# A change to a kernel

A Trainium2 kernel in raw Bass. Each change is traced through the code before it is run; then its result is given, and at the end why.

## The inputs

From the reference program:

~~~python
D_MODEL = 2048
BATCH = 1
SEQ = 256
DEPTH = 1
EPS = 1e-6
ROPE_THETA = 10000.0
Q_BLOCK = 128
MLA_HEADS = 8
MLA_Q_RANK = 768
MLA_KV_RANK = 512
MLA_NOPE = 128
MLA_ROPE = 64
MLA_V = 128
MLA_QK = MLA_NOPE + MLA_ROPE
DIFF_HEADS = 8
DIFF_HD = 64
DIFF_VD = 2 * DIFF_HD
PEER_HEADS = 8
PEER_NKEYS = 128
PEER_EXPERTS = PEER_NKEYS * PEER_NKEYS
PEER_QDIM = 256
PEER_HALF = PEER_QDIM // 2
PEER_TOPK = 16
PEER_CHUNK = 128
OFF_CQ = 0
OFF_CKV = OFF_CQ + MLA_Q_RANK
OFF_KR = OFF_CKV + MLA_KV_RANK
OFF_DQ = OFF_KR + MLA_ROPE
OFF_DK = OFF_DQ + DIFF_HEADS * 2 * DIFF_HD
OFF_DV = OFF_DK + DIFF_HEADS * 2 * DIFF_HD
OFF_GATE = OFF_DV + DIFF_HEADS * DIFF_VD
IN_COLS = OFF_GATE + 2 * D_MODEL
DEPTH_2 = 2
RET_HEADS = 4
RET_HEAD_DIM = D_MODEL // 2 // RET_HEADS
RET_WIDTH = RET_HEADS * RET_HEAD_DIM
CONV_WIDTH = D_MODEL - RET_WIDTH
CONV_K = 3
RET_CHUNK = 128
EVEN_IN = 4 * RET_WIDTH + 4 * CONV_WIDTH
ATTN_HEAD_DIM = 64
ATTN_Q_HEADS = D_MODEL // ATTN_HEAD_DIM
WINDOW = 128
def setup_inputs(seed=0):
    out = dict(first_inputs(seed))
    for name, value in second_inputs(seed + 1).items():
        if name != "x":
            out[name + "_2"] = value
    return out
def setup_inputs(seed=0):
    import zlib
    import numpy as np
    out = dict(_drawn_inputs(seed))
    spreads = {}
    factors = {'b_gate': 4.206,
     'g_cq': 5.305,
     'g_ckv': 3.95,
     'od_norm_w_2': 8.0,
     'od_q_norm_w_2': 8.0,
     'od_k_norm_w_2': 8.0,
     'od_sinks_2': 56.242}
    for name, (base, spread) in spreads.items():
        noise = np.random.default_rng([zlib.crc32(name.encode()), seed]).standard_normal(out[name].shape)
        drawn = base * np.exp(spread * noise) if base else spread * noise
        out[name] = __import__('jax').numpy.asarray(drawn.astype(out[name].dtype))
    for name, factor in factors.items():
        out[name] = (out[name] * factor).astype(out[name].dtype)
    return out
~~~

## The kernel

This version passes the check below. Parts that the changes do not touch are left out, as marked.

~~~python
from contextlib import ExitStack
import concourse.bass as bass
from concourse import mybir
import numpy as np
P = 128
T = 256
D = 2048
F32, F32R, U32 = mybir.dt.float32, mybir.dt.float32r, mybir.dt.uint32
ALU, ACT, AX = mybir.AluOpType, mybir.ActivationFunctionType, mybir.AxisListType
EPS = 1e-6
RAW_SLOTS = 4
DEEP_FROM = {4: 4, 5: 5, 6: 72, 7: 73}
# ... lines 13 to 19 left out
QR, KVR = 768, 512
MLA_SCALE = float(NOPE + ROPE) ** -0.5
DIFF_SCALE = float(64) ** -0.5
LAMBDA_INIT = 0.2
NKEYS, TOPK = 128, 16
H_PEER = 8
RH, RD = 4, 256
AH, AKV, AD = 32, 4, 64
STREAM = [("w_narrow", 8), ("w_att", 64), ("w_gate", 64), ("w_uq", 9), ("w_ukv", 8), ("w_ob", 16), ("w_oa", 16),
          ("w_out", 32), ("w_qp", 32), ("w_u", 256), ("w_v", 256), ("w_ein", 128), ("w_eout", 32),
          ("w_oin", 72), ("w_oout", 32)]
FIRST = {}
_n = 0
for _name, _count in STREAM:
    FIRST[_name] = _n
    _n += _count
N_BLOCKS = _n
GEMMS = {"w_narrow": (1, 8), "w_att": (8, 8), "w_gate": (8, 8), "w_uq": (3, 3), "w_ukv": (4, 2), "w_oa": (4, 4),
         "w_ob": (4, 4), "w_out": (4, 8), "w_qp": (4, 8), "w_ein": (16, 8), "w_eout": (4, 8), "w_oin": (9, 8),
         "w_oout": (4, 8)}
N_EXPERT_TILES = 128
DENSE, TAIL = 192, 64
TAIL_STEPS = H_PEER * TOPK // 2
TAIL_PARTS = 2 * TAIL_STEPS
TAIL_BATCH, TAIL_AHEAD = 8, 12
TAIL_FIRST = 6
ROW_FROM = {3: 28, 4: 29, 5: 30, 6: 31}
ROW_TILE = 23
X2_FROM = 76
EARLY_GROUPS, EARLY_SLOTS = 20, 5
EARLY_TILE = N_EXPERT_TILES - EARLY_GROUPS
V_ORDER = [252, 254, 253, 255]
ROW_SLOTS = 3
N_CELLS = 128 * 128 * DENSE
EVEN_ORDER = [0, 1, 2, 3, 4, 5, 10, 11, 12, 13, 8, 9, 14, 15, 6, 7]
ROUTE_TILES = 88
ROUTE_PAIR, ROUTE_NEXT, ROUTE_ASK = 33, 50, 27
def route_slot(g, step):
    if g == 0:
        return 17 + step
    return 51 + ROUTE_NEXT * (g - 1) + step * (ROUTE_NEXT - 2) // ROUTE_PAIR
GATE_GROUP, GATE_SLOTS = 4, 8
def tail_tile(m):
    return TAIL_FIRST + m * (N_EXPERT_TILES - 2 - TAIL_FIRST) // TAIL_PARTS
def row_slots():
    last = {s: -1 for s in range(ROW_SLOTS)}
    slots, uses, before = [], [], []
    count = [0] * (ROW_SLOTS + len(ROW_FROM))
    for m in range(TAIL_PARTS):
        last.update({n: -1 for n, first in ROW_FROM.items() if first == m})
        s = min(last, key=lambda n: last[n])
        count[s] += 1
        slots.append(s)
        uses.append(count[s])
        before.append(last[s])
        last[s] = m
# ... lines 76 to 81 stand in the diff
HOME_QP = [4, 5, 6, 7, 0, 1, 2, 3]
QP_BANKS = [(0, 1, 6, 7), (2, 3, 4, 5)]
LATE = {"merged": {2: 6, 3: 7}, "h2": {1: 6, 2: 7}, "even": {3: 2, 4: 3}, "h4": {1: 6, 2: 7}, "o3": {3: 6, 4: 7}}
def raw_slots():
    last = {s: None for s in range(RAW_SLOTS)}
    order, slots, uses, before = None, [], [], []
    count = [0] * (RAW_SLOTS + len(DEEP_FROM))
    for g in range(N_BLOCKS):
        v = g - FIRST["w_v"]
        if v < 0:
            s = g % RAW_SLOTS
        elif v < 2 * N_EXPERT_TILES:
            last.update({n: None for n, first in DEEP_FROM.items() if first == v})
            s = min(last, key=lambda n: -1 if last[n] is None else last[n])
        else:
            order = order or sorted(range(RAW_SLOTS), key=lambda n: last[n])
            s = order[(g - FIRST["w_ein"]) % RAW_SLOTS]
        count[s] += 1
        slots.append(s)
        uses.append(count[s])
        before.append(last[s])
        last[s] = g
    return slots, uses, before
RAW_SLOT, RAW_USE, RAW_LAST = raw_slots()
def home(name, q):
    return HOME[name][q] if name in HOME else q
def qp_tile(k):
    return 2 * HOME_QP[k // 2] + k % 2
FIRST_CHUNK = {}
_n = 0
for _name, _ in STREAM:
    FIRST_CHUNK[_name] = _n
    _n += GEMMS[_name][0] if _name in GEMMS else (N_EXPERT_TILES if _name == "w_u" else 0)
class Count:
    def __init__(self):
        self.n = 0
    def next(self, k=1):
        self.n += k
        return self.n
def build(nc, a, out, x2_dram, gates_dram):
    with ExitStack() as ctx:
        def sb(name, cols, dt=F32):
            return ctx.enter_context(nc.sbuf_tensor(name, [P, cols], dt))
        def sem(name):
            return ctx.enter_context(nc.semaphore(name))
        u_low_t = [sb(f"u_low{s}", T) for s in range(2)]
        rstd_row = sb("rstd_row", T)
        iota = sb("iota", P)
        gain = sb("gain", 80)
        iota16 = sb("iota16", 16)
        raw = [sb(f"raw{s}", BLOCK) for s in range(RAW_SLOTS)]
        hi = [sb(f"hi{s}", BLOCK, F32R) for s in range(SPLIT_SLOTS)]
        lo = [sb(f"lo{s}", BLOCK, F32R) for s in range(SPLIT_SLOTS)]
        w_t = [sb(f"w_both{s}", 2 * T, F32R) for s in range(2)]
        w_hi = [v[:, 0:DENSE] for v in w_t]
        w_lo = [v[:, T:T + DENSE] for v in w_t]
# ... lines 138 to 274 left out
        bank = [ctx.enter_context(nc.psum_tensor(f"bank{b}", [P, 512], F32)) for b in range(8)]
# ... lines 276 to 279 left out
        x3_in = sem("x3_in")
# ... lines 281 to 288 left out
        turn_out = sem("turn_out")
# ... lines 290 to 324 left out
        shifted = sem("shifted")
        tail_part = sem("tail_part")
# ... lines 327 to 346 left out
        def _(sp):
# ... lines 348 to 390 left out
            for name, n in STREAM:
# ... lines 392 to 411 left out
                if name == "w_ein":
# ... lines 413 to 435 left out
        def _(gp):
# ... lines 437 to 536 left out
            gp.wait_ge(block_used, 2 * FIRST["w_ein"])
            row("g_final", G_FINAL, 7)
            gp.wait_ge(x3_in, 8)
# ... lines 540 to 581 left out
        TURNS = {
# ... lines 583 to 593 left out
            "h3": [cols(X3, k) for k in range(16)],
# ... lines 595 to 606 left out
        def _(pe):
# ... lines 608 to 653 left out
            def feeder(name, wait, lead=LEAD):
                todo = list(enumerate(pairs(name)))
                def feed(q):
                    while todo and todo[0][0] < q + lead:
                        j, pair = todo.pop(0)
                        wait(j)
                        turn_pair(pair)
                return feed
# ... lines 662 to 751 left out
            gemm_chunk("w_narrow", 0, None, 0, width=320, first_wait=turned_from(turns.n), feed=feeder("h1", x_there, 2))
# ... lines 753 to 882 left out
                g = FIRST_CHUNK["w_u"] + j
                if i is None and j < 2:
                    pe.wait_ge(qpt_out, 4 * 3)
                else:
                    pe.wait_ge(added, j - 1 if i is None else i * 4 + (j - 1))
                for q in range(2):
                    b = FIRST["w_u"] + 2 * j + q
                    h_, l_ = hi[b % 2], lo[b % 2]
                    for half in range(2):
                        there = 2 * b + half + 1
                        tiles = range(4 * half, 4 * half + 4)
                        pe.wait_ge(hi_ready, there if i is None else i * 16 + there)
                        for kk in tiles:
                            high_by_tokens(bank[6 + g % 2], h_, slice(kk * P, kk * P + P), 8 * q + kk, 8 * q + kk == 0)
                        pe.wait_ge(lo_ready, there if i is None else i * 16 + there)
                        for kk in tiles:
                            mm = low_by_tokens(bank[6 + g % 2], l_, slice(kk * P, kk * P + P), 8 * q + kk,
                                               8 * q + kk == 15)
                        mm.then_inc(block_used, 1)
                    if i is None:
                        beside_qp(32 + 2 * j + q)
            for j in range(ROUTE_TILES):
                expert_u(j, None)
            with pe.Fori(0, (N_EXPERT_TILES - ROUTE_TILES) // 4) as i:
                for j in range(4):
                    expert_u(ROUTE_TILES + j, i)
            def expert_v(j, q, b, i, first, last):
                if q == 0:
                    pe.wait_ge(wlo_ready, j + 1 if i is None else i * 2 + (j + 1))
                h_, l_ = hi[b % 2], lo[b % 2]
                w_first = [w_hi[j % 2][:, 0:P], w_lo[j % 2][:, 0:P]]
                w_rest = w_rest_both[j % 2]
                acc = [[bank[4 * t + 2 * q + n][:, :] for t in range(2)] for n in range(2)]
                s = [slice(n * W, n * W + W) for n in range(2)]
                there = 2 * b if i is None else i * 8 + 2 * b
                for n in range(2):
                    pe.wait_ge(hi_ready, there + n + 1)
                    if first and q == 1 and n == 0:
                        pe.wait_ge(added, N_EXPERT_TILES)
                    pe.matmul(acc[n][0], w_first[0], h_[:, s[n]], start=first, stop=False)
                    pe.matmul(acc[n][0], w_first[1], h_[:, s[n]], start=False, stop=False)
                    pe.matmul(acc[n][1], w_rest, h_[:, s[n]], start=first, stop=False)
                pe.wait_ge(lo_ready, there + 2)
                for n in range(2):
                    pe.matmul(acc[n][0], w_first[0], l_[:, s[n]], start=False, stop=last)
                    pe.matmul(acc[n][1], w_rest, l_[:, s[n]], start=False, stop=last).then_inc(block_used, 1)
            pe.wait_ge(score_out, 8)
            for j in range(2):
                for q in range(2):
                    expert_v(j, q, FIRST["w_v"] + 2 * j + q, None, j == 0, False)
            with pe.Fori(1, N_EXPERT_TILES // 2 - 1) as i:
                for j in range(2):
                    for q in range(2):
                        expert_v(j, q, FIRST["w_v"] + 2 * j + q, i, False, False)
            for k in range(4):
                j, q = divmod(V_ORDER[k], 2)
# ... lines 939 to 945 stand in the diff
                else:
                    pe.wait_ge(turn_out, turns.n)
                for o, k0, q0, n in ((0, 0, 0, 256), (256, 128, 128, 128)):
                    for j in range(2):
                        mm = pe.matmul(bank[4 + h % 2][:, o:o + n], T2[:, 8 + 2 * h + j, k0:k0 + 128],
                                       T2[:, 2 * h + j, q0:q0 + n], start=j == 0, stop=j == 1)
                mm.then_inc(ret_mm, 1)
            def ret_values(h):
                pe.wait_ge(ret_s, h + 1)
                if h >= 2:
                    pe.wait_ge(ret_out, h - 1)
                s, dst = ST[h % 2], bank[6 + h % 2]
                v = [P2[:, t, 2048 + h * RD:2048 + (h + 1) * RD] for t in range(2)]
                pe.matmul(dst[:, 0:256], s[:, 0:128], v[0], start=True, stop=True)
                pe.matmul(dst[:, 256:512], s[:, 128:256], v[0], start=True, stop=False)
                pe.matmul(dst[:, 256:512], s[:, 256:384], v[1], start=False, stop=True).then_inc(ret_o, 1)
            def beside_ein(slot):
                if slot in (13, 40, 70):
                    pe.wait_ge(tm_ready, ready.next())
                if 13 <= slot < 21:
                    turn_pair(pairs("ret")[slot - 13])
                if 23 <= slot < 33 and slot % 2 == 1:
                    h = (slot - 23) // 2
                    if h < RH:
                        ret_scores(h)
                    if h >= 1:
                        ret_values(h - 1)
                if 40 <= slot < 44:
                    turn_pair(pairs("conv_z")[slot - 40])
                if 70 <= slot < 74:
                    turn_pair(pairs("conv_g")[slot - 70])
                if slot == 78:
                    pe.wait_ge(tm_ready, ready.next())
# ... lines 979 to 985 stand in the diff
                    pe.wait_ge(tm_ready, ready.next())
            def even_parts(q):
                if q < 4:
                    pe.wait_ge(conv_lo, q + 1)
                else:
                    pe.wait_ge(turn_out, first_even + q - 3)
            def x4_there(j):
                pe.wait_ge(chunk_out, FIRST_CHUNK["w_eout"] + j // 2 + 1)
            def beside_eout(slot):
                if 24 <= slot < 30:
                    x4_there(slot - 24)
                    turn_pair(pairs("h4")[slot - 24])
            gemm("w_eout", tail=4, beside=beside_eout, first_wait=even_parts, feed=late_feeder("even", even_there))
            first_h4 = turns.n - 6
            scores, turn_probs, values = attention_steps(2)
            qk_turns = Count()
            def turn_qk(pair):
                n = qk_turns.next()
                if n > 1:
                    pe.wait_ge(qk_taken, n - 1)
                for k, tile in enumerate(pair):
                    for t in range(2):
                        mm = pe.transpose(bank[7][:, k * T + t * P:k * T + t * P + P], tile[t], ident[:, :])
                mm.then_inc(qk_turned, 1)
            def beside_oin(slot):
                if slot in (16, 17):
                    if slot == 16:
                        pe.wait_ge(tm_ready, ready.next())
                    turn_qk(pairs("swa")[8 + slot - 16])
                g, part = divmod(slot - 16, 8)
                if 0 <= g < AKV and part in (4, 5):
                    if part == 4:
                        pe.wait_ge(tm_ready, ready.next())
                    turn_qk(pairs("swa")[2 * g + part - 4])
                u = slot - 23
                if 0 <= u < AH:
                    if u % 8 == 0:
                        pe.wait_ge(qk_taken, 2 + 2 * (u // 8 + 1))
                    scores(u)
                if 0 <= u - 3 < AH:
                    turn_probs(u - 3)
                if 0 <= u - 5 < AH:
                    values(u - 5)
                if 65 <= slot < 71:
                    if slot % 2 == 1:
                        pe.wait_ge(tm_ready, ready.next())
                    turn_pair(pairs("o3")[slot - 65])
            gemm("w_oin", tail=9, beside=beside_oin, first_wait=turned_from(first_h4), feed=late_feeder("h4", x4_there))
            first_o3 = turns.n - 6
            def o3_there(j):
                if j == 6:
                    pe.wait_ge(tm_ready, ready.next())
            gemm("w_oout", first_wait=turned_from(first_o3), feed=late_feeder("o3", o3_there))
        @block.scalar
        def _(act):
            steps = Count()
# ... lines 1042 to 1087 left out
            def gain_pair(name, g, j):
                n = turns.next()
                act.wait_ge(turned, n)
                for e in range(2):
                    k = 2 * home(name, j) + e
                    ins = act.activation(xt_hi[:, k], bank[4 + n % 2][:, e * T:e * T + T], ACT.Copy,
                                         scale=gain[:, g + 2 * j + e:g + 2 * j + e + 1])
                ins.then_inc(turn_hi, 1)
# ... lines 1096 to 1101 left out
            def whole(give, lead=LEAD):
                def feed(q):
                    for j in range(0 if q < 0 else min(8, lead + q), min(8, lead + q + 1)):
                        give(j)
                return feed
# ... lines 1107 to 1184 left out
            gemm("w_narrow", feed=whole(lambda j: gain_pair("w_narrow", G_H1, j), 2))
# ... lines 1186 to 1242 left out
            def beside_out(slot):
                if slot in (9, 17, 25):
                    square_x2(slot // 8 - 1)
                if 25 <= slot < 31:
                    gain_pair("w_out", G_H2, slot - 25)
# ... lines 1248 to 1266 left out
            gemm("w_qp", tail=4, beside=beside_qp, feed=late("h2", lambda j: gain_pair("w_out", G_H2, j)))
# ... lines 1268 to 1276 left out
            tail_tiles = gates_dram.rearrange("a p c -> (a p c)")[N_CELLS:N_CELLS + 128 * 128 * TAIL]\
                .rearrange("(p j t) -> p j t", p=P, j=N_EXPERT_TILES)
            def gelu(j, i=None):
                k = j // 2
                if i is None:
                    if k >= 2:
                        act.wait_ge(tail_saved[k % 2], 16 * (k // 2))
                    act.wait_ge(added, j + 1)
                    dst = gall_cols[:, j * DENSE:(j + 1) * DENSE]
                else:
                    act.wait_ge(tail_saved[k % 2], i * 16 + 16 * (k // 2))
                    act.wait_ge(added, i * 4 + (j + 1))
                    dst = gall_cols[:, bass.ds(i * (4 * DENSE) + j * DENSE, DENSE)]
                act.activation(STAGE[k % 2][:, j % 2], u_low[j % 2][:, DENSE:T], ACT.Gelu_apprx_tanh)
                act.activation(dst, u_low[j % 2][:, 0:DENSE], ACT.Gelu_apprx_tanh).then_inc(chunk_out, 1)
            def save_tail(k, i=None):
                act.wait_ge(chunk_out, FIRST_CHUNK["w_u"] + (2 * k + 2 if i is None else i * 4 + (2 * k + 2)))
                dst = tail_tiles[:, 2 * k:2 * k + 2] if i is None else tail_tiles[:, bass.ds(i * 4 + 2 * k, 2)]
                act.dma_start(dst, STAGE[k % 2]).then_inc(tail_saved[k % 2], 16)
            def tile_u(j, i=None):
                b = FIRST["w_u"] + 1 + 2 * j
                split(b, i, 8)
                if j % 2 == 1 and (i is not None or j > 1):
                    save_tail((j - 3) // 2, i)
                if i is None:
                    beside_qp(32 + 2 * j)
                if i is not None or j > 0:
                    take_low(j - 1, i)
                split(b + 1, i, 8)
                if i is None:
                    beside_qp(32 + 2 * j + 1)
                if i is not None or j > 0:
                    gelu(j - 1, i)
            for j in range(ROUTE_TILES):
                tile_u(j)
            with act.Fori(0, (N_EXPERT_TILES - ROUTE_TILES) // 4) as i:
                for j in range(4):
                    tile_u(ROUTE_TILES + j, i)
            def high_weights(j):
                if j >= 2:
                    act.wait_ge(block_used, 2 * (FIRST["w_v"] + 2 * (j - 1)))
                act.wait_ge(gated, j // GATE_GROUP + 1)
                act.activation(w_hi[j % 2], GALL[:, j], ACT.Copy).then_inc(whi_ready, 1)
                act.activation(w_rest_hi[j % 2], GALL[:, j, P:DENSE], ACT.Copy).then_inc(whi_ready, 1)
            def shift_rest(n):
                s = slice(n * W, n * W + W)
                act.activation(SHIFTED[0:TAIL, s], bank[4 + n][TAIL:P, :], ACT.Copy).then_inc(shifted, 1)
            def split_v(j):
                b = FIRST["w_v"] + 2 * j + 1
                if j == N_EXPERT_TILES - 2:
                    high_weights(j + 1)
                split(b)
                if j < N_EXPERT_TILES - 2:
                    high_weights(j + 1)
                if j == N_EXPERT_TILES - 1:
                    act.wait_ge(block_used, 2 * (FIRST["w_ein"] - 2))
# ... lines 1333 to 1340 stand in the diff
                if j == N_EXPERT_TILES - 1:
                    act.wait_ge(rows_used, TAIL_PARTS)
                    act.activation(SHIFTED[TAIL:P], ACC[0:TAIL], ACT.Copy).then_inc(shifted, 1)
                split_v(j)
            def silu(v, n):
                act.wait_ge(chunk_out, n + 1)
                act.activation(v, v, ACT.Silu).then_inc(act_out, 1)
            def beside_ein(slot):
                if slot == 36:
                    group_root(ss2[:, 0:8], root[:, 0:8], RD)
                if slot in (65, 66):
                    silu(P2[:, slot - 65, 7168:8192], FIRST_CHUNK["w_ein"] + 13)
                if slot == 75:
                    silu(P2[:, :, 3072:3584], FIRST_CHUNK["w_ein"] + 14)
                if slot == 73:
                    for pair in pairs("ret") + pairs("conv_z") + pairs("conv_g"):
                        turns.next()
                if 73 <= slot < 77:
                    j = slot - 73
                    act.wait_ge(conv_ready, 2 * j + 2)
                    act.wait_ge(block_used, 2 * (FIRST["w_ein"] + 120 + j + 1))
                    act.activation(xt_hi[:, 2 * j:2 * j + 2], T2[:, 8 + 2 * j:10 + 2 * j], ACT.Copy).then_inc(conv_hi, 1)
                if slot == 79:
                    plain_pair("w_eout", 4)
            def head_ein(slot):
                if slot in (0, 1):
                    shift_rest(2 + slot)
                if 2 <= slot < 10:
                    n, t = divmod(slot - 2, 2)
                    act.wait_ge(x3_in, max(2 * n + 2, 4))
                    square(X3[:, t, n * W:n * W + W], JUNK_E[:, t, 0:W], ssq[:, 4 * t + n:4 * t + n + 1])
                if slot == 11:
                    group_root(ss[:, 0:2], root[:, 0:2], D)
                if slot in (15, 16):
                    if slot == 15:
                        act.wait_ge(act_in, gives.next())
                    square(X3[:, slot - 15], JUNK_E[:, slot - 15], ssq[:, slot - 7:slot - 6])
# ... lines 1378 to 1384 stand in the diff
                if q == 0:
                    silu(P2[:, :, 3584:4096], FIRST_CHUNK["w_ein"] + 15)
                if q in LATE["even"]:
                    plain_pair("w_eout", 4 + LATE["even"][q])
            def square_x4(c):
                act.wait_ge(chunk_out, FIRST_CHUNK["w_eout"] + c + 1)
                for t in range(2):
                    square(X3[:, t, c * W:c * W + W], JUNK3[:, t], ssq[:, 4 * t + c:4 * t + c + 1])
            def beside_eout(slot):
                if slot in (9, 17, 25):
                    square_x4(slot // 8 - 1)
                if 25 <= slot < 31:
                    gain_pair("w_oin", G_H4, slot - 25)
            gemm("w_eout", tail=4, beside=beside_eout, feed=feed_even)
            exp, take = attention_steps(2)
            def beside_oin(slot):
                if 0 <= slot - 27 < AH:
                    take(slot - 27)
                if 0 <= slot - 25 < AH:
                    exp(slot - 25)
                if slot == 1:
                    square_x4(3)
                if slot == 4:
                    group_root(ss[:, 0:2], root[:, 0:2], D)
                if slot == 8:
                    act.wait_ge(chunk_out, FIRST_CHUNK["w_oin"] + 1)
                    for t in range(2):
                        act.activation(SQ3[:, t, 0:256], P3[:, t, 2048:2304], ACT.Square).then_inc(sq_ready, 1)
                if slot == 10:
                    group_root(ss3[:, :, 32:36], rt3[:, :, 32:36], AD)
                g, part = divmod(slot - 16, 8)
                if 0 <= g < AKV and part == 0:
                    act.wait_ge(chunk_out, FIRST_CHUNK["w_oin"] + g + 2)
                    for t in range(2):
                        act.activation(SQ3[:, t], P3[:, t, 512 * g:512 * g + 512], ACT.Square).then_inc(sq_ready, 1)
                if 0 <= g < AKV and part == 2:
                    group_root(ss3[:, :, 8 * g:8 * g + 8], rt3[:, :, 8 * g:8 * g + 8], AD)
                if slot in (61, 62, 66):
                    c = {61: 5, 62: 6, 66: 7}[slot]
                    silu(P3[:, :, 512 * c:512 * c + 512], FIRST_CHUNK["w_oin"] + c)
                if 66 <= slot < 72:
                    plain_pair("w_oout", slot - 66)
            gemm("w_oin", tail=9, beside=beside_oin, feed=late("h4", lambda j: gain_pair("w_oin", G_H4, j)))
            def feed_o3(q):
                if q == 0:
                    silu(P3[:, :, 4096:4608], FIRST_CHUNK["w_oin"] + 8)
                if q in LATE["o3"]:
                    plain_pair("w_oout", LATE["o3"][q])
            gemm("w_oout", feed=feed_o3)
            act.wait_ge(last_out, 2)
            act.dma_start(out[P:2 * P, 3 * W:4 * W], X3[:, 1, 3 * W:4 * W]).then_inc(out_saved, 16)
        @block.vector
        def _(dve):
            steps = Count()
            turns = Count()
            roots = Count()
# ... lines 1441 to 1502 left out
            def gain_pair(name, g, j):
                n = turns.next()
                dve.wait_ge(turn_hi, n_hi.next())
                for e in range(2):
                    k = 2 * home(name, j) + e
                    ins = dve.scalar_tensor_tensor(out=xt_lo[:, k], in0=bank[4 + n % 2][:, e * T:e * T + T],
                                                   scalar=gain[:, g + 2 * j + e:g + 2 * j + e + 1],
                                                   in1=xt_hi[:, k].bitcast(F32), op0=ALU.mult, op1=ALU.subtract)
                ins.then_inc(turn_out, 1)
            def whole(give, lead=LEAD):
                def feed(q):
                    for j in range(0 if q < 0 else min(8, lead + q), min(8, lead + q + 1)):
                        give(j)
                return feed
# ... lines 1517 to 1627 left out
            gemm("w_narrow", lambda c, i, t, acc: dve.tensor_copy(CQV[:, t, 512:832], acc[:, 0:320]),
                 feed=whole(lambda j: gain_pair("w_narrow", G_H1, j), 2))
            def head_att(slot):
                if slot == 2:
                    dve.wait_ge(gains_turned, 2)
                    done(dve.tensor_copy(gain[:, 16:80], bank[7][:, 0:64]))
                    done(dve.tensor_tensor(gain[:, G_E:G_E + 16], gain[:, G_E:G_E + 16], gain[:, G_F:G_F + 16], ALU.mult))
# ... lines 1635 to 1807 left out
            def beside_out(slot):
                if 25 <= slot < 31:
                    gain_pair("w_out", G_H2, slot - 25)
# ... lines 1811 to 1964 left out
            for slot in range(32):
                split(FIRST["w_qp"] + 1 + slot)
                if slot in LATE["h2"]:
                    gain_pair("w_out", G_H2, LATE["h2"][slot])
# ... lines 1969 to 1981 left out
                    add_u(b // 2 - 1)
                beside_qp(32 + b)
                beside_route(32 + b)
            with dve.Fori(0, (EARLY_TILE - ROUTE_TILES) // 4) as i:
                for n in range(8):
                    split(FIRST["w_u"] + 1 + 2 * ROUTE_TILES + n, i, 8)
                    if n % 2 == 0:
                        add_u(ROUTE_TILES - 1 + n // 2, i)
            for j in range(EARLY_TILE, N_EXPERT_TILES):
                split(FIRST["w_u"] + 1 + 2 * j)
                add_u(j - 1)
                split(FIRST["w_u"] + 2 + 2 * j)
                gate(j - EARLY_TILE)
            def low_weights(j):
                dve.wait_ge(whi_ready, 2 * j + 2)
                dve.tensor_tensor(w_lo[j % 2], GALL[:, j], w_hi[j % 2].bitcast(F32), ALU.subtract)\
                   .then_inc(wlo_ready, 1)
            def weigh(k):
                dve.wait_ge(elems_in[k], 16 * TAIL_BATCH)
                c = slice(k * TAIL_BATCH, (k + 1) * TAIL_BATCH)
                dve.tensor_tensor(TAIL_W[:, c], TAIL_W[:, c], TAIL_A[:, c], ALU.mult).then_inc(weighed, 1)
            def add_rows(m):
                i, part = divmod(m, 2)
                if m % (2 * TAIL_BATCH) == 0:
                    weigh(i // TAIL_BATCH)
                    dve.wait_ge(weighed, i // TAIL_BATCH + 1)
                if m == 0:
                    dve.wait_ge(acc_zeroed, 1)
                    dve.wait_ge(acc_in, 16)
                if m >= 2:
                    dve.wait_ge(rows_used, m - 1)
                dve.wait_ge(rows_in[ROW_SLOT[m]], 16 * ROW_USE[m])
                s = ACC[:, part * BLOCK:part * BLOCK + BLOCK]
                dve.scalar_tensor_tensor(out=s, in0=ROWS[ROW_SLOT[m]], scalar=TAIL_W[:, i:i + 1], in1=s,
                                         op0=ALU.mult, op1=ALU.add).then_inc(rows_used, 1)
            low_weights(0)
            add_u(N_EXPERT_TILES - 1)
            def add_first(n):
                s = slice(n * W, n * W + W)
                dve.tensor_tensor(X3[:, 0, s], bank[n][:, :], H2[:, 0, s], ALU.add).then_inc(x3_in, 1)
            def add_rest(n):
                s = slice(n * W, n * W + W)
                if n == 0:
                    dve.wait_ge(shifted, 1)
                dve.tensor_tensor(ACC[0:TAIL, s], bank[4 + n][0:TAIL, :], H2[0:TAIL, 1, s], ALU.add).then_inc(tail_part, 1)
            def add_shifted(n):
                s = slice(n * W, n * W + W)
                dve.wait_ge(shifted, n + 2)
                dve.wait_ge(tail_part, n + 1)
                dve.tensor_tensor(X3[:, 1, s], ACC[:, s], SHIFTED[:, s], ALU.add).then_inc(x3_in, 1)
            m = 0
            for j in range(N_EXPERT_TILES):
                b = FIRST["w_v"] + 2 * j + 1
                if j == N_EXPERT_TILES - 2:
                    low_weights(j + 1)
                if j == N_EXPERT_TILES - 1:
# ... lines 2038 to 2045 stand in the diff
                n = j // GATE_GROUP + 1
                if j % GATE_GROUP == 1 and EARLY_GROUPS <= n < N_EXPERT_TILES // GATE_GROUP:
                    gate(n)
                if j == N_EXPERT_TILES - 1:
                    add_shifted(0)
                    add_rest(1)
                    add_shifted(1)
                split(b + 1, parts=1 if j + 1 < N_EXPERT_TILES else 2)
                while m < TAIL_PARTS and tail_tile(m) <= j:
                    add_rows(m)
                    m += 1
            def ret_take(h):
                dve.wait_ge(ret_o, h + 1)
                for t in range(2):
                    ins = dve.tensor_copy(O2[:, t, h * RD:(h + 1) * RD], bank[6 + h % 2][:, t * RD:(t + 1) * RD])
                ins.then_inc(ret_out, 1)
            sq2 = SCR2[:, 0:2048].rearrange("p (n d) -> p n d", n=8)
            o8 = O2.rearrange("p t (h d) -> p (t h) d", h=4)
            def beside_ein(slot):
                if slot == 0:
                    dve.wait_ge(chunk_out, FIRST_CHUNK["w_ein"] + 6)
                    dve.wait_ge(side[6], SIDE_N[6])
                if slot < 12:
                    t, part = divmod(slot, 6)
                    q = heads(P2[:, t, 0:2048], 8)
                    h = RD // 2
                    c = COS2[:, t].unsqueeze(1).to_broadcast([P, 8, h])
                    s = SIN2[:, t].unsqueeze(1).to_broadcast([P, 8, h])
                    if part == 0:
                        dve.tensor_tensor(sq2[:, :, 0:h], q[:, :, h:RD], s, ALU.mult)
                    if part == 1:
                        done(dve.tensor_tensor(sq2[:, :, h:RD], q[:, :, 0:h], s, ALU.mult))
                    if part == 2:
                        dve.tensor_tensor(q[:, :, 0:h], q[:, :, 0:h], c, ALU.mult)
                    if part == 3:
                        done(dve.tensor_tensor(q[:, :, h:RD], q[:, :, h:RD], c, ALU.mult))
                    if part == 4:
                        dve.tensor_tensor(q[:, :, 0:h], q[:, :, 0:h], sq2[:, :, 0:h], ALU.subtract)
                    if part == 5:
                        done(dve.tensor_tensor(q[:, :, h:RD], q[:, :, h:RD], sq2[:, :, h:RD], ALU.add))
                if slot == 12:
                    ready()
                if 14 <= slot < 22:
                    turn_take("ret", T2, slot - 14)
                if 24 <= slot < 32 and slot % 2 == 0:
                    h = (slot - 24) // 2
                    dve.wait_ge(ret_mm, h + 1)
                    if h >= 2:
                        dve.wait_ge(ret_o, h - 1)
                    dve.scalar_tensor_tensor(out=ST[h % 2], in0=bank[4 + h % 2][:, 0:384], scalar=float(RD) ** -0.5,
                                             in1=DECAY[:, h], op0=ALU.mult, op1=ALU.mult).then_inc(ret_s, 1)
                if 26 <= slot < 34 and slot % 2 == 0:
                    ret_take((slot - 26) // 2)
                if slot == 33:
                    dve.wait_ge(ret_out, RH)
                    done(dve.tensor_tensor(sq2, o8, o8, ALU.mult))
# ... lines 2102 to 2110 left out
                if slot in (36, 38):
                    t = slot // 2 - 18
                    dve.wait_ge(chunk_out, FIRST_CHUNK["w_ein"] + 10)
# ... lines 2114 to 2138 left out
                    dve.wait_ge(act_out, gives.next())
                    done(mul(P2[:, slot - 67, 4096:5120], P2[:, slot - 67, 7168:8192]))
                if slot == 69:
                    ready()
                if 71 <= slot < 75:
                    n = turns.next()
                    j = slot - 71
                    dve.wait_ge(turned, n)
                    for e in range(2):
                        k = 2 * j + e
                        ins = dve.tensor_tensor(T2[:, 8 + k], T2[:, k], bank[4 + n % 2][:, e * T:e * T + T], ALU.mult)
                        ins.then_inc(conv_ready, 1)
                    dve.wait_ge(conv_ready, 2 * j + 2)
                    dve.sem_inc(turn_out, 1)
                if 74 <= slot < 78:
                    j = slot - 74
                    dve.wait_ge(conv_hi, j + 1)
                    dve.tensor_tensor(xt_lo[:, 2 * j:2 * j + 2], T2[:, 8 + 2 * j:10 + 2 * j],
                                      xt_hi[:, 2 * j:2 * j + 2].bitcast(F32), ALU.subtract).then_inc(conv_lo, 1)
                if slot == 77:
                    dve.wait_ge(act_out, gives.next())
                    done(mul(O2[:, :, 0:512], P2[:, :, 3072:3584]))
                    ready()
                if slot == 79:
                    plain_pair("w_eout", 4)
            def head_ein(slot):
                if slot == 0:
                    dve.wait_ge(block_used, 2 * FIRST["w_ein"])
                if slot in (0, 1):
                    add_first(2 + slot)
                    add_rest(2 + slot)
                    add_shifted(2 + slot)
                if slot == 10:
                    sum_squares(2 + 8 + 8)
                    dve.wait_ge(side[7], SIDE_N[7])
                if 10 <= slot < 14:
                    t, half = divmod(slot - 10, 2)
                    v = X3[:, t, 1024 * half:1024 * half + 1024]
                    done(mul(v, G_FINAL[:, 1024 * half:1024 * half + 1024]))
                if slot == 13:
                    root_to(rs_f)
                    dve.sem_inc(act_in, 1)
                if slot == 18:
                    dve.wait_ge(squared, 2 + 8 + 8 + 2)
                    done(dve.tensor_tensor(ss[:, 0:2], ssq[:, 8:10], rs_f, ALU.mult))
                    done(dve.tensor_tensor(ss[:, 0:2], ss[:, 0:2], rs_f, ALU.mult))
                    dve.sem_inc(norm_in, 1)
                if slot == 21:
                    root_to(rs_e)
                    done(dve.tensor_tensor(rs_e, rs_e, rs_f, ALU.mult))
                if slot in (21, 22):
                    t = slot - 21
                    v = P2[:, t, 0:1024]
                    done(dve.tensor_scalar(v, v, rs_e[:, t:t + 1], None, ALU.mult))
            def take_ein(c, i, t, acc):
                dst = P2[:, t, span(EVEN_ORDER[c], None)] if i is None else P2[:, t, span(c, i)]
                if c < 2 and i is None:
# ... lines 2196 to 2202 stand in the diff
                if q == 1:
                    dve.wait_ge(act_out, gives.next())
                    done(mul(O2[:, :, 512:1024], P2[:, :, 3584:4096]))
                    ready()
                    dve.sem_inc(region_free, 1)
                if q in LATE["even"]:
                    plain_pair("w_eout", 4 + LATE["even"][q])
            add_x3 = lambda c, i, t, acc: dve.tensor_tensor(X3[:, t, span(c, i)], acc[:, :], X3[:, t, span(c, i)],
                                                            ALU.add)
            def beside_eout(slot):
                if 25 <= slot < 31:
                    gain_pair("w_oin", G_H4, slot - 25)
            gemm("w_eout", lambda c, i, t, acc: dve.scalar_tensor_tensor(
                out=X3[:, t, span(c, i)], in0=X3[:, t, span(c, i)], scalar=rs_f[:, t:t + 1], in1=acc[:, :],
                op0=ALU.mult, op1=ALU.add), tail=4, beside=beside_eout,
                feed=feed_even)
            mask, take = attention_steps(2)
            qk_turns = Count()
            norm3 = float(AD) ** -0.5
            def take_qk(j):
                n = qk_turns.next()
                dve.wait_ge(qk_turned, n)
                if j >= 8:
                    g = 2 * (j - 8)
                    k = bank[7][:, :].rearrange("p (g t) -> p g t", g=2)
                    dve.tensor_copy(KZ3[0:64, g:g + 2, 0], k[0:64])
                    dve.tensor_copy(KZ3[64:128, g:g + 2, 1], k[64:128]).then_inc(qk_taken, 1)
                    return
                dve.tensor_copy(T3[:, 2 * j:2 * j + 2].rearrange("p a b -> p (a b)"), bank[7][:, :]).then_inc(qk_taken, 1)
            def turned_half(v, rot, sin, n):
                dve.tensor_tensor(rot[:, :, 0:32], v[:, :, 32:64], sin[:, 0:32].unsqueeze(1).to_broadcast([P, n, 32]),
                                  ALU.mult)
                return dve.tensor_tensor(rot[:, :, 32:64], v[:, :, 0:32],
                                         sin[:, 32:64].unsqueeze(1).to_broadcast([P, n, 32]), ALU.mult)
            def beside_oin(slot):
                if 0 <= slot - 24 < AH:
                    mask(slot - 24)
                if 0 <= slot - 29 < AH:
                    take(slot - 29)
                if slot == 3:
                    sum_squares(2 + 8 + 8 + 2 + 8)
                if slot == 6:
                    root_to(rs_h4)
                if slot == 4:
                    dve.wait_ge(side[9], SIDE_N[9])
                    for g64, cos, sin in ((QN, COSQ, SINQ), (KN, COSK, SINK)):
                        g2 = g64.unsqueeze(1)
                        dve.tensor_tensor(cos, COS3, g2.to_broadcast([P, 2, 64]), ALU.mult)
                        dve.tensor_tensor(sin[:, :, 0:32], SIN3[:, :, 0:32], g2[:, :, 32:64].to_broadcast([P, 2, 32]),
                                          ALU.mult)
                        ins = dve.tensor_tensor(sin[:, :, 32:64], SIN3[:, :, 32:64],
                                                g2[:, :, 0:32].to_broadcast([P, 2, 32]), ALU.mult)
                    done(ins)
                if slot == 7:
                    dve.memset(KZ3[64:128, :, 0], 0.0)
                    done(dve.memset(KZ3[0:64, :, 1], 0.0))
# ... lines 2259 to 2321 left out
            gemm("w_oin", take_oin, tail=9, beside=beside_oin, feed=late("h4", lambda j: gain_pair("w_oin", G_H4, j)))
# ... lines 2323 to 2361 left out
def prepare(v):
# ... lines 2363 to 2368 left out
    a = {
# ... lines 2370 to 2374 left out
        "w_ein": _chunks(_blocks(v["ev_w_in_2"][0]), EVEN_ORDER), "w_eout": _blocks(v["ev_w_out_2"][0]),
# ... lines 2376 to 2402 left out
~~~

## The check

Each version is built for the chip and then run in the instruction-level simulator with its race detector on. The run must end, and the outputs must be finite and agree with the reference within bounds. A version can fail by a data race, a semaphore race, a deadlock, NaN or inf, wrong values, a read of memory that it has not written, or a refusal by the build. The simulator fills memory that was never written with NaN and refuses most reads of bytes that still belong to an earlier tile. The race detector takes semaphore waits and drains, with what follows from them, as order. Queue order serves between TensorE's matmuls and transposes, except in the row-tile case below; on another engine it does not order a compute instruction's write after an earlier compute instruction's read, whatever the distance. It also counts as data races, when nothing orders them, two engines on one PSUM bank and 32-partition quadrant, reads included; two matmuls from different row tiles of one tiling mode into one bank and quadrant; and two Pool instructions in which different Q7 cores both read or both write the same 16 partitions, the cores being counted from each operand's start partition. A wait on an engine's compute instruction covers its earlier compute instructions. Most reads of SBUF or PSUM bytes last written under another tensor's name are refused, padding included.

## Change 1, to the kernel above

~~~diff
--- before.py
+++ after.py
@@ -76,6 +76,7 @@
     return slots, uses, before
 ROW_SLOT, ROW_USE, ROW_LAST = row_slots()
 LEAD = 3
+EIN_LEAD = 2
 G_H1, G_H2, G_E, G_H4, G_F = range(0, 80, 16)
 OIN_ORDER = [4, 0, 1, 2, 3, 5, 6, 7, 8]
 HOME = {"w_ukv": [3, 4], "w_ob": [0, 1, 2, 5], "w_out": [4, 5, 6, 7, 0, 1, 2, 3]}
@@ -939,7 +940,9 @@
                 expert_v(j, q, FIRST["w_v"] + 2 * N_EXPERT_TILES - 4 + k, None, False, j == N_EXPERT_TILES - 1)
             def x3_there(j):
                 if j % 2 == 0:
-                    pe.wait_ge(x3_in, max(j + 2, 4))
+                    pe.wait_ge(x3_in, {0: 3, 2: 4, 4: 6, 6: 8}[j])
+                if j == 1:
+                    pe.wait_ge(tail_part, 2)
             def ret_scores(h):
                 if h >= 2:
                     pe.wait_ge(ret_s, h - 1)
@@ -979,7 +982,7 @@
                 if slot >= 78:
                     turn_pair(pairs("even")[slot - 78])
             gemm("w_ein", head=2, tail=10, beside=beside_ein, first_wait=turned_from(turns.n),
-                 feed=feeder("h3", x3_there))
+                 feed=feeder("h3", x3_there, EIN_LEAD))
             first_even = turns.n - 2
             def even_there(j):
                 if j == 2:
@@ -1333,8 +1336,8 @@
                     for n in range(2):
                         shift_rest(n)
                 split(b + 1)
+            high_weights(0)
             take_low(N_EXPERT_TILES - 1)
-            high_weights(0)
             gelu(N_EXPERT_TILES - 1)
             save_tail(N_EXPERT_TILES // 2 - 1)
             for j in range(N_EXPERT_TILES):
@@ -1378,7 +1381,7 @@
                 if slot == 19:
                     group_root(ss[:, 0:2], root[:, 0:2], D)
             gemm("w_ein", head=4, tail=10, beside=beside_ein, beside_head=head_ein,
-                 feed=whole(lambda j: gain_pair("w_ein", G_E, j)))
+                 feed=whole(lambda j: gain_pair("w_ein", G_E, j), EIN_LEAD))
             def feed_even(q):
                 if q == -1:
                     plain_pair("w_eout", 5)
@@ -2038,8 +2041,8 @@
                     dve.wait_ge(block_used, 2 * (FIRST["w_ein"] - 2))
                     dve.wait_ge(side[5], SIDE_N[5])
                     add_first(0)
+                    add_rest(0)
                     add_first(1)
-                    add_rest(0)
                 split(b, parts=1)
                 if j < N_EXPERT_TILES - 2:
                     low_weights(j + 1)
@@ -2196,7 +2199,7 @@
                     return dve.tensor_copy(dst, acc[:, :])
                 return dve.tensor_scalar(dst, acc[:, :], rs_e[:, t:t + 1], None, ALU.mult)
             gemm("w_ein", take_ein, head=4, tail=10, beside=beside_ein, beside_head=head_ein,
-                 feed=whole(lambda j: gain_pair("w_ein", G_E, j)))
+                 feed=whole(lambda j: gain_pair("w_ein", G_E, j), EIN_LEAD))
             def feed_even(q):
                 if q == -1:
                     plain_pair("w_eout", 5)
~~~

### Trace

1. The hunks in order:
   - `EIN_LEAD = 2` is added.
   - PE `x3_there`: the wait for pair 0 drops from `x3_in` 4 to 3. Pair 1 gains `tail_part >= 2`. Pairs 2, 4 and 6 stay at 4, 6 and 8.
   - The PE feeder for `h3` takes lead 2.
   - ACT: `high_weights(0)` moves ahead of `take_low(127)`. This touches `w_hi[0]`, `w_rest_hi[0]` and `whi_ready`.
   - ACT feed for `w_ein` takes lead 2.
   - DVE: `add_rest(0)` moves ahead of `add_first(1)`. This touches banks 4 and 1, ACC, `tail_part` and `x3_in`.
   - DVE feed for `w_ein` takes lead 2.

2. Do the leads agree? PE `todo[0][0] < q + lead` at q=0 gives pairs 0 and 1, and at q=1 pair 2. The ACT and DVE `whole` gives `range(0, 2)` at q=-1, pair 2 at q=0, and pair 7 at q=5. All eight pairs are produced and consumed in one order. The same helper with lead 2 serves `w_narrow`. Counts match.

3. Can moving `high_weights(0)` close a cycle? It waits for `gated >= 1`, and DVE runs `gate(0)` at tile 108, before `low_weights(0)`. DVE then has `low_weights(0)` waiting for `whi_ready >= 2`, followed by `add_u(127)`. ACT now supplies `whi_ready` before `take_low(127)`, and gelu(127) still follows with `added >= 128`. No edge points backwards. `w_hi[0]` is in `w_both0`, a tensor of its own. The definition of `w_rest_hi` is left out, so nothing is concluded from it.

4. Does the DVE swap break a count? `add_rest(0)` waits for `shifted >= 1`, the ACT copy of `ACC[0:TAIL]`, before it overwrites ACC. ACT reaches that copy after `rows_used`, all of whose increments stand earlier on DVE. Its bank 4 input is complete by `block_used >= 2 * (FIRST["w_ein"] - 2)`, because `V_ORDER` puts both q=0 blocks first. `add_first` and `add_rest` use different semaphores, so their sequences stay intact.

5. `x3_in` by hand: 1 is first(0), 2 first(1), 3 shifted(0), 4 shifted(1), 5 first(2), 6 shifted(2), 7 first(3), 8 shifted(3). Pair 0 reads X3 columns 0:256 and pair 1 columns 256:512, both in chunk 0. Value 3 covers `X3[:, 0, 0:W]` and `X3[:, 1, 0:W]`. Pairs 2 and 3 need chunk 1, value 4. The X3 data is ordered.

6. Which PSUM banks do pairs 0 and 1 overwrite? The consumers read `bank[4 + n % 2]`, so two successive pairs take banks 4 and 5. Those banks held the token-rest sums:
   - bank 4 is read by ACT `shift_rest(0)` and DVE `add_rest(0)`;
   - bank 5 is read by ACT `shift_rest(1)` and DVE `add_rest(1)`.

   Bank 4: `x3_in >= 3` implies `add_shifted(0)`, which waited for `shifted >= 2` and `tail_part >= 1`. Both readers are finished.

7. Bank 5: is it free for pair 1? `shifted` is 1 after the ACC copy, 2 after `shift_rest(0)`, 3 after `shift_rest(1)`. On DVE, `add_shifted(0)` waits for only 2. Then `add_rest(1)` has no `shifted` wait, since that stands under `if n == 0`, and it raises `tail_part` to 2. So `tail_part >= 2` covers DVE's read of bank 5, partitions 0:64, but not ACT's read of partitions 64:128 in `bank[4 + n][TAIL:P, :]`. The wait that requires 3 is in `add_shifted(1)`, the fourth `x3_in` increment, which PE used to wait for before pair 0.

8. Does another edge reach `shift_rest(1)`? The last w_v block waits for `hi_ready` from ACT `split(b)`, issued before the shifts, and for `lo_ready` from DVE `split(b, parts=1)`, before `add_shifted(0)`. ACT `split(b + 1)` comes after the shifts but produces the first w_ein block, needed by the matmuls that follow the transposes. The body of `turn_pair` is left out; a wait for release of its bank by earlier turns would concern older work. The exact place of `feed(0)` inside `gemm` is also left out. If it stood behind the `hi_ready` of w_ein block 0, the read would be covered; the feed exists to precede those matmuls.

9. If parity gave bank 5 to pair 0, the result is worse: `x3_in >= 3` covers neither `add_rest(1)` nor `shift_rest(1)`. Pair 0's order therefore depends on the left-out count, while bank 5 is exposed either way.

10. The transposes write 128 partitions, so they share quadrants 2 and 3 with the ACT read. The Trainium skill's PSUM page says a TensorE write and a ScalarE read of one bank and quadrant need ordering. Timing may separate them, but no printed semaphore does. The X3 data, weights and leads hold. The forecast is a data race on bank 5 between pair 1 (or 0) and `shift_rest(1)`, subject to the unseen placement of the feed.

Verdict before the run: it fails with a data race (chance of passing: 23 in 100).

### Result

The version failed with a data race.

~~~text
PsumBankConflict: PSUM bank conflict (core 0): PE WRITE(bank5) and the earlier DVE READ(bank5) both use PSUM bank 5, partitions 0-31, and nothing orders them: the earlier instruction is DVE instruction #2713 and engine PE is only synchronized with DVE instructions through #2712.
Prior Instruction I-27872 : DVE TensorTensor out=[dt.float32@hall_set+25088:[[32768, 64], [1, 512]]] in=[dt.float32@bank5_set:[[512, 64], [1, 512]], dt.float32@hall_set+8704:[[32768, 64], [1, 512]]] op=AluOpType.add  update:S[tail_part]++1
Current Instruction I-11280 :  PE Matmult wait:S[turn_out]>=55 out=[dt.float32@bank5_set:[[512, 128], [1, 128]]] in=[dt.float32@ident_set:[[128, 128], [1, 128]], dt.float32@hall_set:[[32768, 128], [1, 128]]] start_tensor_calc=True stop_tensor_calc=True is_transpose=True tile_size=(128, 128) tile_position=(0, 0) 
~~~

## Trying a fix

Step 9 found it: pair 0 draws bank 5. PE is synchronized through DVE #2712, consistent with `add_shifted(0)`, whereas #2713 is `add_rest(1)`. Pair 0 therefore needs `tail_part >= 2` and, for step 7's ACT reader, `shifted >= 3`; the guard at `j == 1` stands one pair late.

~~~diff
--- before.py
+++ after.py
@@ -942,6 +942,7 @@
                 if j % 2 == 0:
                     pe.wait_ge(x3_in, {0: 3, 2: 4, 4: 6, 6: 8}[j])
-                if j == 1:
+                if j == 0:
                     pe.wait_ge(tail_part, 2)
+                    pe.wait_ge(shifted, 3)
             def ret_scores(h):
                 if h >= 2:
~~~

Before pair 0 writes bank 5, PE now waits for its DVE reader and its ACT reader. Bank 4, which goes to pair 1, is already covered by `x3_in >= 3`. Both added counts are reached without any work of the new product, so no cycle closes. `add_shifted(1)` stays outside the wait. The remaining risk is an alias or an accumulator bank in left-out lines that relied on the old count of 4; it looks small. Chance of passing: 86 in 100.

The patched version passed the check.

The run confirms that no bank 5 conflict is left in the check. It does not test the two waits apart, so the need for `shifted` 3 rests on the printed code, and the patched version was not run on a chip. The patch cures the fault. It gives up only the overlap of pair 0 with `add_rest(1)` and `shift_rest(1)`. The lead of 2, both reorderings and the freedom from `add_shifted(1)` stay.

## Why change 1 failed

The deciding rule, stated in the check and in the Trainium skill's PSUM page, is that two engines on one bank and quadrant need an order, reads included.

Before the change, pair 0 waited for `x3_in` 4. That is `add_shifted(1)`, which itself waits for `shifted` 3 and `tail_part` 2, so both reads of bank 5 were covered.

A chip could be harmed: the page gives a `PSUM_COLLISION` and wrong data on overlap, and an early transpose would overwrite unread sums.

The trace in hindsight. Steps 7 and 9 decided it. Step 9's conditional case, "covers neither `add_rest(1)` nor `shift_rest(1)`", is the one that occurred.

Step 7 asks of bank 5 "is it free for pair 1?", which gives the bank to the wrong pair. It goes to pair 0, and the alternating `bank[4 + n % 2]` gives pair 1 bank 4.

Step 10 names `shift_rest(1)` as the racing reader; the reported one is `add_rest(1)`, against pair 0.

The result settles the parity, which step 9 left to unprinted lines, and shows that no unprinted wait covers `add_rest(1)`. It does not settle step 8's doubt: a feed behind the `hi_ready` of w_ein block 0 would be ordered after ACT's read but not after DVE's. By the printed waits `shift_rest(1)` was open too, and the patched version orders it with `shifted` 3.

To carry over. When a wait before reusing PSUM banks is lowered because its data is ready sooner, list every reader of the old contents for each bank the first writes can take, and check that each is covered before the write that actually takes that bank.
